# Modulation column sums through VectorE block transposes, and HGRN2 level scores placed by quadrant matmuls into one PSUM bank

A Trainium2 kernel in raw Bass, reviewed for correctness before it was run.

## The reference

~~~python
import math
import jax, jax.numpy as jnp
from jax import lax
import numpy as np
D_MODEL = 1024
BATCH = 1
SEQ = 512
DEPTH = 2
CHUNK = 64
Q_BLOCK = 128
HEAD_DIM = 64
SB_HEADS = 8
SW_Q_HEADS = 8
SW_KV_HEADS = 2
SW_WINDOW = 128
SW_WINDOW_CHUNKS = SW_WINDOW // CHUNK
SB_W = SB_HEADS * HEAD_DIM
SW_Q_W = SW_Q_HEADS * HEAD_DIM
SW_KV_W = SW_KV_HEADS * HEAD_DIM
AB_IN = 3 * SB_W + SW_Q_W + 2 * SW_KV_W
AB_MIX = SB_W + SW_Q_W
HG_DK = 128
HG_HEADS = D_MODEL // HG_DK
HG_DV = D_MODEL // HG_HEADS
HG_KEY = HG_HEADS * HG_DK
HG_VAL = HG_HEADS * HG_DV
HG_IN = 2 * HG_KEY + 2 * HG_VAL
D_FF = 2816
CONV_W = 3
EPS = 1e-6
N_EVEN = (DEPTH + 1) // 2
N_ODD = DEPTH // 2
kernel_name = "chunk_causal_stickbreak_swa_hgrn2_hybrid"
def rms_norm(x, g):
    xf = x.astype(jnp.float32)
    y = xf * lax.rsqrt(jnp.mean(xf * xf, axis=-1, keepdims=True) + EPS)
    return (y * g.astype(jnp.float32)).astype(x.dtype)
def modulate(h, shift, scale):
    return h * (1 + scale[:, None, :]) + shift[:, None, :]
def alibi_slopes(n):
    return jnp.exp2(-8.0 * jnp.arange(1, n + 1, dtype=jnp.float32) / n)
def stick_breaking_attention(q, k, v):
    b, s, h, d = q.shape
    nb = s // Q_BLOCK
    qf = q.astype(jnp.float32) * (d ** -0.5)
    kf = k.astype(jnp.float32)
    vf = v.astype(jnp.float32)
    qb = qf.reshape(b, nb, Q_BLOCK, h, d).transpose(1, 0, 3, 2, 4)
    key_pos = jnp.arange(s)
    def block(args):
        qblk, n = args
        z = jnp.einsum('bhqd,bshd->bhqs', qblk, kf)
        q_pos = n * Q_BLOCK + jnp.arange(Q_BLOCK)
        strict = key_pos[None, :] < q_pos[:, None]
        log_keep = jnp.where(strict, jax.nn.log_sigmoid(-z), 0.0)
        later = lax.cumsum(log_keep, axis=3, reverse=True) - log_keep
        wts = jnp.where(strict, jnp.exp(jax.nn.log_sigmoid(z) + later), 0.0)
        return jnp.einsum('bhqs,bshd->bqhd', wts, vf)
    out = lax.map(block, (qb, jnp.arange(nb)))
    return out.transpose(1, 0, 2, 3, 4).reshape(b, s, h * d)
def sliding_window_sink_attention(q, k, v, sinks):
    b, s, hq, d = q.shape
    hkv = k.shape[2]
    g = hq // hkv
    nb = s // Q_BLOCK
    qb = (q.astype(jnp.float32) * (d ** -0.5)).reshape(b, nb, Q_BLOCK, hkv, g, d)
    def band(t):
        tb = t.astype(jnp.float32).reshape(b, nb, Q_BLOCK, hkv, d)
        prev = jnp.pad(tb, ((0, 0), (1, 0), (0, 0), (0, 0), (0, 0)))[:, :-1]
        return jnp.concatenate([prev, tb], axis=2)
    kb, vb = band(k), band(v)
    logits = jnp.einsum('bnqkgd,bnskd->bnkgqs', qb, kb)
    qi = jnp.arange(Q_BLOCK)
    kj = jnp.arange(2 * Q_BLOCK)
    dist = qi[:, None] - (kj[None, :] - Q_BLOCK)
    chunk_gap = qi[:, None] // CHUNK - (kj[None, :] // CHUNK - Q_BLOCK // CHUNK)
    in_window = (chunk_gap >= 0) & (chunk_gap < SW_WINDOW_CHUNKS)
    valid = (jnp.arange(nb)[:, None, None] * Q_BLOCK + kj[None, None, :] - Q_BLOCK) >= 0
    mask = in_window[None] & valid
    slopes = alibi_slopes(hq).reshape(hkv, g)
    bias = -slopes[:, :, None, None] * jnp.abs(dist).astype(jnp.float32)
    logits = jnp.where(mask[None, :, None, None], logits + bias, -jnp.inf)
    sink = sinks.astype(jnp.float32).reshape(hkv, g)[None, None, :, :, None, None]
    m = jnp.maximum(jnp.max(logits, axis=-1, keepdims=True), sink)
    p = jnp.exp(logits - m)
    denom = jnp.sum(p, axis=-1, keepdims=True) + jnp.exp(sink - m)
    out = jnp.einsum('bnkgqs,bnskd->bnqkgd', p / denom, vb)
    return out.reshape(b, s, hq * d)
def stick_window_mixer(h, w_in, sinks, w_out):
    b, s, _ = h.shape
    proj = h @ w_in
    cuts = [int(v) for v in np.cumsum([SB_W, SB_W, SB_W, SW_Q_W, SW_KV_W])]
    sq, sk, sv, wq, wk, wv = jnp.split(proj, cuts, axis=-1)
    o_sb = stick_breaking_attention(sq.reshape(b, s, SB_HEADS, HEAD_DIM),
                                    sk.reshape(b, s, SB_HEADS, HEAD_DIM),
                                    sv.reshape(b, s, SB_HEADS, HEAD_DIM))
    o_sw = sliding_window_sink_attention(wq.reshape(b, s, SW_Q_HEADS, HEAD_DIM),
                                         wk.reshape(b, s, SW_KV_HEADS, HEAD_DIM),
                                         wv.reshape(b, s, SW_KV_HEADS, HEAD_DIM), sinks)
    o = jnp.concatenate([o_sb, o_sw], axis=-1).astype(h.dtype)
    return o @ w_out
def hgrn2_recurrence(q, k, v, log_f):
    b, s, h, dk = q.shape
    dv = v.shape[-1]
    nc = s // CHUNK
    def to_chunks(t):
        return t.reshape(b, nc, CHUNK, h, t.shape[-1]).transpose(1, 0, 3, 2, 4)
    causal = jnp.tril(jnp.ones((CHUNK, CHUNK), dtype=bool))
    def step(state, xs):
        qc, kc, vc, lfc = xs
        cum = jnp.cumsum(lfc, axis=2)
        o_inter = jnp.einsum('bhtk,bhkv->bhtv', qc * jnp.exp(cum), state)
        diff = cum[:, :, :, None, :] - cum[:, :, None, :, :]
        decay = jnp.exp(jnp.where(causal[:, :, None], diff, -jnp.inf))
        scores = jnp.einsum('bhtk,bhsk,bhtsk->bhts', qc, kc, decay)
        o = o_inter + jnp.einsum('bhts,bhsv->bhtv', scores, vc)
        last = cum[:, :, -1:, :]
        new_state = (jnp.exp(last[:, :, 0, :])[..., None] * state
                     + jnp.einsum('bhsk,bhsv->bhkv', kc * jnp.exp(last - cum), vc))
        return new_state, o
    s0 = jnp.zeros((b, h, dk, dv), jnp.float32)
    _, out = lax.scan(step, s0, (to_chunks(q), to_chunks(k), to_chunks(v), to_chunks(log_f)))
    return out.transpose(1, 0, 3, 2, 4).reshape(b, s, h, dv)
def hgrn2_mixer(h, w_in, lb, onorm_g, w_out):
    b, s, _ = h.shape
    proj = h @ w_in
    q, fr, i, g = jnp.split(proj, [HG_KEY, 2 * HG_KEY, 2 * HG_KEY + HG_VAL], axis=-1)
    lb = lb.astype(jnp.float32)
    log_f = jnp.logaddexp(jnp.log(lb), jnp.log1p(-lb) + jax.nn.log_sigmoid(fr.astype(jnp.float32)))
    k = -jnp.expm1(log_f)
    o = hgrn2_recurrence(q.astype(jnp.float32).reshape(b, s, HG_HEADS, HG_DK),
                         k.reshape(b, s, HG_HEADS, HG_DK),
                         i.astype(jnp.float32).reshape(b, s, HG_HEADS, HG_DV),
                         log_f.reshape(b, s, HG_HEADS, HG_DK))
    o = rms_norm(o, onorm_g) * jax.nn.silu(g.astype(jnp.float32).reshape(b, s, HG_HEADS, HG_DV))
    return o.reshape(b, s, HG_VAL).astype(h.dtype) @ w_out
def conv_ffn(h, w_gate, w_up, conv_w, conv_b, w_down):
    a = h @ w_gate
    a = lax.conv_general_dilated(a, conv_w[:, None, :], window_strides=(1,),
                                 padding=[(CONV_W - 1, 0)],
                                 dimension_numbers=('NWC', 'WIO', 'NWC'),
                                 feature_group_count=D_FF) + conv_b
    return (jax.nn.gelu(a) * (h @ w_up)) @ w_down
def setup_inputs(seed: int = 0) -> dict:
    key = jax.random.key(seed)
    ks = jax.random.split(key, 24)
    f32 = jnp.float32
    def nrm(k, shape, scale):
        return jax.random.normal(k, shape, f32) * scale
    return {
        "x": nrm(ks[0], (BATCH, SEQ, D_MODEL), 1.0),
        "c": nrm(ks[1], (BATCH, D_MODEL), 1.0),
        "ada_w": nrm(ks[2], (DEPTH, D_MODEL, 6 * D_MODEL), 0.5 * D_MODEL ** -0.5),
        "ada_b": nrm(ks[3], (DEPTH, 6 * D_MODEL), 0.01),
        "norm_mix_g": 1.0 + nrm(ks[4], (DEPTH, D_MODEL), 0.02),
        "norm_ffn_g": 1.0 + nrm(ks[5], (DEPTH, D_MODEL), 0.02),
        "ab_w_in": nrm(ks[6], (N_EVEN, D_MODEL, AB_IN), D_MODEL ** -0.5),
        "ab_sinks": nrm(ks[7], (N_EVEN, SW_Q_HEADS), 0.5),
        "ab_w_out": nrm(ks[8], (N_EVEN, AB_MIX, D_MODEL), AB_MIX ** -0.5),
        "hg_w_in": nrm(ks[9], (N_ODD, D_MODEL, HG_IN), D_MODEL ** -0.5),
        "hg_lb_gamma": nrm(ks[10], (DEPTH, HG_KEY), 1.0),
        "hg_onorm_g": 1.0 + nrm(ks[11], (N_ODD, HG_DV), 0.02),
        "hg_w_out": nrm(ks[12], (N_ODD, HG_VAL, D_MODEL), HG_VAL ** -0.5),
        "ffn_w_gate": nrm(ks[13], (DEPTH, D_MODEL, D_FF), D_MODEL ** -0.5),
        "ffn_w_up": nrm(ks[14], (DEPTH, D_MODEL, D_FF), D_MODEL ** -0.5),
        "ffn_conv_w": nrm(ks[15], (DEPTH, CONV_W, D_FF), CONV_W ** -0.5),
        "ffn_conv_b": nrm(ks[16], (DEPTH, D_FF), 0.01),
        "ffn_w_down": nrm(ks[17], (DEPTH, D_FF, D_MODEL), D_FF ** -0.5),
        "final_g": 1.0 + nrm(ks[18], (D_MODEL,), 0.02),
    }
def reference(x, c, ada_w, ada_b, norm_mix_g, norm_ffn_g, ab_w_in, ab_sinks, ab_w_out,
              hg_w_in, hg_lb_gamma, hg_onorm_g, hg_w_out, ffn_w_gate, ffn_w_up,
              ffn_conv_w, ffn_conv_b, ffn_w_down, final_g):
    lb_soft = jax.nn.softmax(hg_lb_gamma.astype(jnp.float32), axis=0)
    lb_all = jnp.cumsum(lb_soft, axis=0) - lb_soft[0]
    cond = jax.nn.silu(c)
    for l in range(DEPTH):
        mod = cond @ ada_w[l] + ada_b[l]
        sh1, sc1, g1, sh2, sc2, g2 = jnp.split(mod, 6, axis=-1)
        h = modulate(rms_norm(x, norm_mix_g[l]), sh1, sc1)
        j = l // 2
        if l % 2 == 0:
            y = stick_window_mixer(h, ab_w_in[j], ab_sinks[j], ab_w_out[j])
        else:
            y = hgrn2_mixer(h, hg_w_in[j], lb_all[l], hg_onorm_g[j], hg_w_out[j])
        x = x + g1[:, None, :] * y
        h = modulate(rms_norm(x, norm_ffn_g[l]), sh2, sc2)
        x = x + g2[:, None, :] * conv_ffn(h, ffn_w_gate[l], ffn_w_up[l], ffn_conv_w[l],
                                          ffn_conv_b[l], ffn_w_down[l])
    return rms_norm(x, final_g)
_drawn_inputs = setup_inputs
def setup_inputs(seed=0):
    import zlib
    import numpy as np
    out = dict(_drawn_inputs(seed))
    spreads = {}
    factors = {'ada_b': 3.217,
     'norm_mix_g': 6.092,
     'norm_ffn_g': 6.072,
     'ab_sinks': 8.0,
     'hg_onorm_g': 23.357,
     'ffn_conv_b': 8.0,
     'final_g': 8.262}
    for name, (base, spread) in spreads.items():
        noise = np.random.default_rng([zlib.crc32(name.encode()), seed]).standard_normal(out[name].shape)
        drawn = base * np.exp(spread * noise) if base else spread * noise
        out[name] = __import__('jax').numpy.asarray(drawn.astype(out[name].dtype))
    for name, factor in factors.items():
        out[name] = (out[name] * factor).astype(out[name].dtype)
    return out
~~~

## The kernel before

This version passed the check below.

Parts that the change does not touch are left out, as marked.

~~~python
from contextlib import ExitStack
import concourse.bass as bass
import numpy as np
from concourse import mybir
F32 = mybir.dt.float32
F32R = mybir.dt.float32r
U32 = mybir.dt.uint32
ALU = mybir.AluOpType
ACT = mybir.ActivationFunctionType
AX = mybir.AxisListType
P = 128
SEQ = 512
D = 1024
DC = D // P
TB = SEQ // P
DEPTH = 2
HEAD = 64
SB_HEADS = 8
SW_HEADS = 8
SW_GROUP = 4
CHUNK = 64
HG_HEADS = 8
D_FF = 2816
FB = D_FF // P
EPS = 1e-6
NEG = -1e30
BASE = 8
HALVES = (8, 16, 32, 64)
LEVELS = len(HALVES)
E_Q, E_K, E_TAIL, E_LEVEL = 0, 1, 2, 3
BELOW_ONE = 1.0 - 2.0 ** -24
CLAMP = 40.0
EXP_LN_SET = "natural_log_exp_and_others"
GELU_SET = "gelu_apprx_tanh_and_others"
MODS = 6
LAG = 2
KEEP_CLOCK = {1: 4, 2: 4, 3: 2}
LINE = 16
UNIT = 1024
SQ, SK, SV, WQ, WK, WV = 0, 4, 8, 12, 16, 17
QUAD = [SQ, SK, SV, WK]
STEPS0 = [
# ... lines 43 to 55 left out
U_FFN0 = U_OUT0 + DC
U_DOWN0 = U_FFN0 + 2 * FB
U_IN1 = U_DOWN0 + FB
U_OUT1 = U_IN1 + 4 * HG_HEADS
U_FFN1 = U_OUT1 + DC
U_DOWN1 = U_FFN1 + 2 * FB
U_END = U_DOWN1 + FB
HALF = FB // 2
ADA_SLOTS = 3
MOD_IN_UNIT0 = {SQ + 3: 2}
MOD_FROM = 3
GAP_MODS = (4, 9, 10, 11)
MOD_COLUMNS = [(), (), (), (0, 1), (2, 3), (4, 5), (6,), (7,)]
HEAD_BLOCKS = [2, 2, 2, 2, 2, 3, 3, 2]
MISC = (
    ["small", "first0", "first1"]
    + [f"V{b}" if kind == "T" else f"mod{MOD_IN_UNIT0[b]}" for kind, b in STEPS0
       if kind == "T" or kind == "u" and b in MOD_IN_UNIT0]
    + ["mod3", "norm1", "mod5", "mod6", "mod7", "mod8", "norm2"]
    + [name for p in range(HG_HEADS)
       for name in [f"key{p}", f"kv{p}", f"osq{p}"]]
    + ["norm3", "fin"]
)
MISC_AT = {name: i for i, name in enumerate(MISC)}
PAIRS = [U_OUT0, U_FFN0, U_IN1, U_OUT1, U_FFN1]
BEHIND_PAIR = {u + 2: i + 1 for i, u in enumerate(PAIRS)}
HALF_UNIT = UNIT // 2
# ... lines 83 to 85 left out
Z_OFF = [0, 512, 896, 1152]
Z_LEN = [SEQ - P * j for j in range(TB)]
Z_ALL = sum(Z_LEN)
LATER_FIRST = tuple(reversed(range(TB)))
def constant_tables():
    s = np.arange(P)[:, None]
    q = np.arange(P)[None, :]
    ident = np.eye(P)
    ones = np.ones((P, P))
    suffix = np.where(s >= q, -1.0, 0.0)
    strict = np.where(s < q, 0.0, NEG)
    bands = []
    for first in (-P, 0):
        gap = s // CHUNK - (q + first) // CHUNK
        bands.append(np.where((gap >= 0) & (gap < 2), -np.abs(s - (q + first)), NEG))
    tables = np.concatenate([ident, ones, suffix, -ones, strict] + bands * 2, axis=1)
    base = (s <= q) & (s // BASE == q // BASE)
    levels = np.zeros((P, LEVELS, 2 * P))
    n = np.arange(2 * P) % 64
    for j, half in enumerate(HALVES):
        start = (n // half) * 2 * half
        levels[:, j, :] = (s >= start) & (s < start + half)
    levels = np.concatenate([base, levels.reshape(P, -1)], axis=1)
    return tables.astype(np.float32), levels.astype(np.float32)
def trunk(nc, x, c, ada_w, ada_b, norm_mix_g, norm_ffn_g, ab_w_in, ab_sinks, ab_w_out, hg_w_in,
          hg_lb_gamma, hg_onorm_g, hg_w_out, ffn_w_gate, ffn_w_up, ffn_conv_w, ffn_conv_b,
          ffn_w_down, final_g, tables, level_masks, out):
    with ExitStack() as ctx:
        def sem(name):
            return ctx.enter_context(nc.semaphore(name))
        def sb(name, shape, dt=F32, scope=ctx):
            return scope.enter_context(nc.sbuf_tensor(name, shape, dt))
        def bank(name):
            return ctx.enter_context(nc.psum_tensor(name, [P, 512], F32))
        xT = sb("xT", [P, DC, SEQ])
        hT_hi = sb("hT_hi", [P, DC, SEQ], F32R)
        with ExitStack() as before:
            x_hat = sb("x_hat", [P, DC, SEQ], F32, before)
        hT_lo = sb("hT_lo", [P, DC, SEQ], F32R)
        w_raw = sb("w_raw", [P, 2, UNIT])
        w_hi = sb("w_hi", [P, 2, UNIT], F32R)
        w_lo = sb("w_lo", [P, 2, UNIT], F32R)
        ada_raw = sb("ada_raw", [P, ADA_SLOTS, UNIT])
        ada_sum = sb("ada_sum", [P, 4, UNIT])
        normed = sb("normed", [P, 2, SEQ + LINE])
        h32 = sb("h32", [P, 2, SEQ])
        square = sb("square", [P, 2, SEQ])
        sumsq = sb("sumsq", [P, SEQ])
        rstd = sb("rstd", [P, SEQ])
        table = sb("table", [P, 2 * P])
        ident, ones = table[:, 0:P], table[:, P:2 * P]
        small = sb("small", [P, 4, 96])
        mod = sb("mod", [P, DEPTH * MODS, DC])
        scale_g = sb("scale_g", [P, 4, DC])
        cond = sb("cond", [P, 3, DC])
        lower = sb("lower", [P, 3, DC])
        c_now = sb("c_now", [P, LINE])
# ... lines 143 to 173 left out
        with ExitStack() as s1:
            vT1 = sb("vT1", [P, SEQ], F32, s1)
            v_nat1 = sb("v_nat1", [P, TB, P], F32, s1)
            k_hg = sb("k_hg", [P, SEQ], F32, s1)
            q_hg = sb("q_hg", [P, SEQ], F32, s1)
            cum = sb("cum", [P, SEQ], F32, s1)
            decay = sb("decay", [P, SEQ], F32, s1)
            level_e = sb("level_e", [P, E_LEVEL + LEVELS, SEQ], F32, s1)
            level_k = sb("level_k", [P, LEVELS, SEQ], F32, s1)
            level_q = sb("level_q", [P, LEVELS, 2 * P], F32, s1)
            gate_o = sb("gate_o", [P, 2, SEQ], F32, s1)
            scores = sb("scores", [P, SEQ], F32, s1)
            states = sb("states", [P, 3, P], F32, s1)
            key_nat = sb("key_nat", [P, 3, P], F32, s1)
            masks = sb("masks", [P, P + LEVELS * 2 * P], F32, s1)
            oT1 = sb("oT1", [P, 2, SEQ], F32, s1)
            oT_hi = sb("oT_hi", [P, DC, SEQ], F32R, s1)
            oT_lo = sb("oT_lo", [P, DC, SEQ], F32R, s1)
            last_dec = sb("last_dec", [P, 2, TB], F32, s1)
        starts = rstd
        fin_rstd = rstd
        k_odd = [h32[:, 0, :], h32[:, 1, :], square[:, 0, :], square[:, 1, :]]
        q_odd = [normed[:, 0, LINE:LINE + SEQ], normed[:, 1, LINE:LINE + SEQ], sumsq[:], rstd[:]]
        base_k, base_q = ada_raw[:, 2, 0:SEQ], ada_raw[:, 2, SEQ:2 * SEQ]
        tail_k = ada_raw[:, 0, 0:SEQ]
        q_dec = ada_raw[:, 1, :].rearrange("p (a n) -> p a n", a=2)
        gated_hi, gated_lo = [], []
# ... lines 201 to 252 left out
        unit_mm = sem("unit_mm")
        proj_free = [sem("proj_free0"), sem("proj_free1")]
        misc_full = sem("misc_full")
        misc_free = sem("misc_free")
        small_clear = sem("small_clear")
        act_chain = sem("act_chain")
        dve_chain = sem("dve_chain")
        tables_ready = sem("tables_ready")
        small_ready = sem("small_ready")
        cond_exp = sem("cond_exp")
        cond_ready = sem("cond_ready")
        ada_used = sem("ada_used")
        sum_dve = sem("sum_dve")
        mod_ready = sem("mod_ready")
        gap_full = sem("gap_full")
        gap_free = sem("gap_free")
        xt_full = sem("xt_full")
        x_new = sem("x_new")
        sq_done = sem("sq_done")
        ss_done = sem("ss_done")
        rstd_done = sem("rstd_done")
        normed_done = sem("normed_done")
        h_hi = sem("h_hi")
        h_lo = sem("h_lo")
        tile_ready = sem("tile_ready")
# ... lines 278 to 367 left out
        def _(sp):
            def slot_free(u):
                sp.wait_ge(lo_done, u - 1 - len(QUAD))
            def load(slot, dst_shape, src):
                a, b = dst_shape
                sp.dma_start(w_raw[:, slot, :].rearrange("p (a b) -> p a b", a=a, b=b),
                             src).then_inc(raw_in[slot], 16)
            def columns(w, at, n=P):
                return w[:, bass.ds(at, n)].rearrange("(k p) n -> p k n", p=P)
# ... lines 377 to 472 left out
        def _(act):
# ... lines 474 to 813 left out
            act.wait_ge(fin_sum, 1)
            nc.scalar.activation(fin_rstd[:, 0:TB], misc[:, 0:TB], ACT.Ln, bias=EPS, scale=1.0 / D).then_inc(fin_log, 1)
            act.wait_ge(fin_log, 1)
            nc.scalar.activation(fin_rstd[:, 0:TB], fin_rstd[:, 0:TB], ACT.Exp, scale=-0.5).then_inc(rstd_done, 1)
            act.wait_ge(rstd_done, 4)
            for i in range(TB):
# ... lines 820 to 828 left out
        def _(dve):
# ... lines 830 to 838 left out
            def quad_split(u):
                dve.wait_ge(hi_done, u + 1)
                hi, lo = (w_hi[:, u, :], w_lo[:, u, :]) if u < 2 else (quad_hi[u % 2], quad_lo[u % 2])
                nc.vector.tensor_tensor(lo, w_raw[:, u % 2, :], hi.bitcast(F32), ALU.subtract).then_inc(quad_low, 1)
            def split_first(u):
                dve.wait_ge(half_hi, BEHIND_PAIR[u])
# ... lines 845 to 850 left out
            def add_squares(n, dc):
                if 0 < dc < DC - 2:
                    dve.wait_ge(sq_done, 8 * (n - 1) + dc + 1)
                    if 5 * (n - 1) + dc - 1:
                        dve.wait_ge(ss_done, 5 * (n - 1) + dc - 1)
                    nc.vector.tensor_tensor(sumsq[:], sumsq[:], square[:, dc % 2, :], ALU.add).then_inc(ss_done, 1)
            def normalise(n):
                base = h_base[f"norm{n}"]
# ... lines 859 to 861 left out
                for dc in range(DC + 1):
                    if dc < DC:
                        if dc >= 2:
                            dve.wait_ge(h_lo, base + dc - 1)
                        nc.vector.scalar_tensor_tensor(out=normed[:, dc % 2, 2:2 + SEQ], in0=xT[:, dc, :],
                                                       scalar=scale_g[:, n, dc:dc + 1], in1=rstd[:],
                                                       op0=ALU.mult, op1=ALU.mult).then_inc(normed_done, 1)
                    if dc:
                        d = dc - 1
                        dve.wait_ge(h_hi, base + d + 1)
                        nc.vector.scalar_tensor_tensor(out=hT_lo[:, d, :], in0=normed[:, d % 2, 2:2 + SEQ],
                                                       scalar=shift[:, d:d + 1], in1=hT_hi[:, d, :].bitcast(F32),
                                                       op0=ALU.add, op1=ALU.subtract).then_inc(h_lo, 1)
            def low(base, dc, src):
                dve.wait_ge(h_hi, base + dc + 1)
                nc.vector.tensor_tensor(hT_lo[:, dc, :], src, hT_hi[:, dc, :].bitcast(F32), ALU.subtract
                                        ).then_inc(h_lo, 1)
            def mod_group(g):
                bias = bias_col[:, g * DC:(g + 1) * DC]
                dve.wait_ge(misc_full, MISC_AT[f"mod{g}"] + 1)
                nc.vector.tensor_tensor(mod[:, g, :], misc[:, 0:DC], bias, ALU.add).then_inc(misc_free, 1)
                dve.wait_ge(misc_free, MISC_AT[f"mod{g}"] + 1)
                if g % 3 == 1:
                    nc.vector.scalar_tensor_tensor(out=scale_g[:, g // 3, :], in0=mod[:, g, :], scalar=1.0,
                                                   in1=norm_g[g // 3], op0=ALU.add, op1=ALU.mult
                                                   ).then_inc(mod_ready, 1)
            def gap_mod(g, bank):
                at = GAP_MODS.index(g) + 1
                dve.wait_ge(gap_full, at)
                nc.vector.tensor_tensor(mod[:, g, :], bank[:, 0:DC], bias_col[:, g * DC:(g + 1) * DC], ALU.add
                                        ).then_inc(gap_free, 1)
# ... lines 893 to 897 left out
            dve.wait_ge(table_in, 16)
            nc.vector.tensor_copy(ident_r[:], ident).then_inc(gp_done, 1)
            for h in range(SW_HEADS):
                nc.vector.tensor_scalar(slope_r[:, h, :], ident, 2.0 ** (-8.0 * (h + 1) / SW_HEADS), None,
# ... lines 902 to 905 left out
            link(nc.vector.reciprocal(cond[:, 0, :], cond[:, 1, :]))
            nc.vector.tensor_tensor(cond[:, 2, :], c_col, cond[:, 0, :], ALU.mult).then_inc(cond_ready, 1)
            dve.wait_ge(cond_ready, 1)
            def first_block(h, i):
# ... lines 910 to 912 left out
                if i == 0:
                    nc.vector.tensor_scalar(acc, raw, scale, None, ALU.mult).then_inc(first_used, 1)
                else:
                    dve.wait_ge(first_used, DC * h + i)
                    nc.vector.scalar_tensor_tensor(out=acc, in0=raw, scalar=scale, in1=acc, op0=ALU.mult,
                                                   op1=ALU.add).then_inc(first_used, 1)
            def first_columns(h):
                dcs = slice(HALVES0 * h, HALVES0 * (h + 1))
                dve.wait_ge(misc_full, MISC_AT[f"first{h}"] + 1)
                nc.vector.tensor_tensor(mod[:, 0:2, dcs], misc[:, 0:DC].rearrange("p (g k) -> p g k", g=2),
                                        bias_col[:, 0:2 * DC].rearrange("p (g k) -> p g k", g=2)[:, :, dcs], ALU.add
                                        ).then_inc(misc_free, 1)
                dve.wait_ge(misc_free, MISC_AT[f"first{h}"] + 1)
                nc.vector.scalar_tensor_tensor(out=scale_g[:, 0, dcs], in0=mod[:, 1, dcs], scalar=1.0,
                                               in1=norm_g[0][:, dcs], op0=ALU.add, op1=ALU.mult
                                               ).then_inc(first_mods, 1)
            def first_low(dc):
                h = dc // HALVES0
                if dc % HALVES0 == 0:
# ... lines 932 to 935 left out
                    nc.vector.tensor_scalar(normed[:, 0, 2:2 + SEQ], x_hat[:, dc, :], scale_g[:, 0, dc:dc + 1],
                                            mod[:, 0, dc:dc + 1], ALU.mult, ALU.add).then_inc(first_normed, 1)
                    dve.wait_ge(first_normed, h + 1)
                else:
                    dve.wait_ge(normed_done, dc - h)
                dve.wait_ge(h_hi, dc + 1)
                nc.vector.tensor_tensor(hT_lo[:, dc, :], normed[:, dc % 2, 2:2 + SEQ], hT_hi[:, dc, :].bitcast(F32),
                                        ALU.subtract).then_inc(h_lo, 1)
            def ada_block(g, k):
                j = g * DC + k
                m = j - 2 * DC
                dve.wait_ge(ada_in[m % ADA_SLOTS], 16 * (m // ADA_SLOTS + 1))
                raw = ada_raw[:, m % ADA_SLOTS, :]
                acc, scale = ada_sum[:, g % 4, :], cond[:, 2, k:k + 1]
                if k == 0:
                    if g >= 6:
                        if g - 4 in GAP_MODS:
                            dve.wait_ge(gap_full, GAP_MODS.index(g - 4) + 1)
                        else:
                            dve.wait_ge(misc_full, MISC_AT[f"mod{g - 4}"] + 1)
                    nc.vector.tensor_scalar(acc, raw, scale, None, ALU.mult).then_inc(ada_used, 1)
                else:
                    dve.wait_ge(ada_used, m)
                    nc.vector.scalar_tensor_tensor(out=acc, in0=raw, scalar=scale, in1=acc, op0=ALU.mult,
                                                   op1=ALU.add).then_inc(ada_used, 1)
            ada_next = [2 * DC]
            def ada_blocks(n):
                for j in range(ada_next[0], ada_next[0] + n):
                    ada_block(*divmod(j, DC))
                ada_next[0] += n
            for i in range(DC):
                first_block(0, i)
            dve.wait_ge(misc_free, MISC_AT["small"] + 1)
            nc.vector.tensor_tensor(lower[:, 0, :], gamma[0], gamma[1], ALU.subtract).then_inc(small_ready, 1)
            quad_split(0)
            first_columns(0)
            first_low(0)
            quad_split(1)
# ... lines 974 to 981 left out
            first_low(HALVES0)
            quad_split(3)
            for dc in range(HALVES0 + 1, DC):
                first_low(dc)
            dve.wait_ge(lower_exp, 1)
            link(nc.vector.tensor_scalar(lower[:, 0, :], lower[:, 1, :], 1.0, None, ALU.add))
            link(nc.vector.reciprocal(lower[:, 1, :], lower[:, 0, :]))
            link(nc.vector.tensor_scalar(lower[:, 2, :], lower[:, 1, :], -1.0, 1.0, ALU.mult, ALU.add))
            dve.wait_ge(const_in, 16)
            dve.wait_ge(bands_in, 16)
            link(nc.vector.tensor_copy(table_r[:], table2))
            dve.wait_ge(xt_full, DC)
            def clear_keys(pairs_of_heads):
                for hp in pairs_of_heads:
                    nc.vector.memset(k_sb[HEAD:P, hp, :], 0.0).then_inc(k_clear, 1)
                    nc.vector.memset(k_odd[hp][0:HEAD, :], 0.0).then_inc(k_clear, 1)
            clear_keys(range(0, 1))
            def clear_queries():
                for hp in range(4):
                    nc.vector.memset(q_sw[HEAD:P, hp, :], 0.0).then_inc(q_clear, 1)
                    nc.vector.memset(q_odd[hp][0:HEAD, :], 0.0).then_inc(q_clear, 1)
            def window_max(h):
                s = h % 3
                for b in range(TB):
                    z, lo, _, n = window_block(b, s)
# ... lines 1007 to 1024 left out
            def window_out(h):
                dve.wait_ge(pv_done, SB_HEADS + h + 1)
                nc.vector.tensor_copy(oT0[:, 4 + h // 2, :], obank[:]).then_inc(o_free, 1)
            u = len(QUAD)
            for kind, b in STEPS0:
# ... lines 1030 to 1039 left out
                elif kind == "u":
                    if b != WQ + 3:
                        split(u + 2, u % 2)
                    if b >= WQ:
                        dve.wait_ge(unit_mm, u + 1)
                        src = proj[u % 2]
                        if b == WV:
                            dve.wait_ge(misc_full, MISC_AT["V0"] + 1)
                            nc.vector.tensor_copy(vT0[:, 0, :], src[:]).then_inc(proj_free[u % 2], 1)
                        else:
                            hp = b - WQ
# ... lines 1051 to 1081 left out
                elif kind == "C":
                    dve.wait_ge(pv_done, b + 1)
                    nc.vector.tensor_copy(oT0[:, b // 2, :], obank[:]).then_inc(o_free, 1)
            window_norm(1)
            window_copy(0)
# ... lines 1087 to 1104 left out
            def out_units(u0, n, gate):
                for o in range(DC):
# ... lines 1107 to 1113 left out
                    nc.vector.scalar_tensor_tensor(out=xT[:, o, :], in0=banks[o % 4][:],
                                                   scalar=mod[:, gate, o:o + 1], in1=xT[:, o, :],
                                                   op0=ALU.mult, op1=ALU.add).then_inc(x_new, 1)
                    add_squares(n, o)
                    if n == 1 and o < DC - 2:
# ... lines 1119 to 1131 left out
            def ffn(layer, u0, base, first_block, blocks):
                lc = chain[0]
                def one(f, with_block=False):
# ... lines 1135 to 1157 left out
                    split(u + 3, 1)
                    dve.wait_ge(gp_hi, base + f + 1)
                    at = gated_lo[layer][:, bass.ds(f, 1), :].rearrange("p a n -> p (a n)")
                    hi = gated_hi[layer][:, bass.ds(f, 1), :].rearrange("p a n -> p (a n)")
# ... lines 1162 to 1169 left out
            def down(u0, n, gate, last=False):
                def final_scale(dc):
                    dve.wait_ge(x_new, 8 * n + dc + 1)
                    nc.vector.tensor_scalar(fin_x[dc], xT[:, dc, :], fin_g[:, dc:dc + 1], None, ALU.mult
                                            ).then_inc(fin_y, 1)
                def half_out(half, u):
                    for q in range(4):
                        dc = 4 * half + q
                        if q < 3:
                            dve.wait_ge(down_full, 3 * (n - 2 + half) + q + 1)
                        else:
                            dve.wait_ge(unit_mm, u)
                        nc.vector.scalar_tensor_tensor(out=xT[:, dc, :], in0=down_banks[half][q][:],
                                                       scalar=mod[:, gate, dc:dc + 1], in1=xT[:, dc, :],
                                                       op0=ALU.mult, op1=ALU.add).then_inc(x_new, 1)
                        if last and half:
                            if q == 1:
# ... lines 1187 to 1245 left out
            for h in range(HG_HEADS + 1):
# ... lines 1247 to 1258 left out
                if h < HG_HEADS:
                    dve.wait_ge(unit_mm, u + 1)
                    nc.vector.tensor_scalar(f_tile, proj[0][:], CLAMP, None, ALU.min).then_inc(f_clamped, 1)
                    if h:
                        split(u + 2, 0)
                    else:
                        split_second(u + 2)
                if h:
# ... lines 1267 to 1269 left out
                    nc.vector.copy_predicated(scores[:].rearrange("p (t n) -> p t n", t=TB), m,
                                              zb[0][:].rearrange("p (t n) -> p t n", t=TB)
                                              ).then_inc(score_done, 1)
                if h < HG_HEADS:
                    dve.wait_ge(fexp_done, h + 1)
# ... lines 1275 to 1282 left out
                                                 ).then_inc(cum_done, 1)
                    dve.wait_ge(cum_done, h + 1)
                    v = cum[:].rearrange("p (b r) -> p b r", r=BASE)
                    mid = v[:, :, BASE // 2 - 1:BASE // 2].to_broadcast([P, SEQ // BASE, BASE])
                    nc.vector.tensor_tensor(level_e[:, E_Q, :].rearrange("p (b r) -> p b r", r=BASE), v, mid,
                                            ALU.subtract)
                    v = cum[:].rearrange("p (t n) -> p t n", n=P)
                    nc.vector.tensor_tensor(level_e[:, E_TAIL, :].rearrange("p (t n) -> p t n", n=P),
                                            v[:, :, P - 1:P].to_broadcast([P, TB, P]), v, ALU.subtract
                                            ).then_inc(diff_done, 1)
                if h:
                    dve.wait_ge(lev_full, p + 1)
                    for j in range(LEVELS):
                        half = HALVES[j]
                        _, dst = halves(scores[:], j)
                        src = zb[1 + j // 2][:, 256 * (j % 2):256 * (j % 2) + 256].rearrange("p (b r) -> p b r", r=half)
                        m = masks[:, P + 2 * P * j:P + 2 * P * (j + 1)].bitcast(U32).rearrange("p (b r) -> p b r", r=half)
                        dve.wait_ge(score_done, (LEVELS + 1) * p + j + 1)
                        nc.vector.copy_predicated(dst, m, src).then_inc(score_done, 1)
                    dve.wait_ge(misc_full, MISC_AT[f"kv{p}"] + 1)
                    link(nc.vector.tensor_copy(states[:, 0, :], misc[:, 0:P]))
                    link(nc.vector.scalar_tensor_tensor(
                        out=states[:, 1, :], in0=states[:, 0, :], scalar=last_dec[:, p % 2, 1:2],
                        in1=misc[:, P:2 * P], op0=ALU.mult, op1=ALU.add))
                    nc.vector.scalar_tensor_tensor(
                        out=states[:, 2, :], in0=states[:, 1, :], scalar=last_dec[:, p % 2, 2:3],
                        in1=misc[:, 2 * P:3 * P], op0=ALU.mult, op1=ALU.add).then_inc(misc_free, 1)
                if h < HG_HEADS:
                    for j in range(LEVELS):
                        a, b, mid, to_mid, from_mid = level_views(j)
                        nc.vector.tensor_tensor(to_mid, mid, a, ALU.subtract)
                        last = nc.vector.tensor_tensor(from_mid, b, mid, ALU.subtract)
                    last.then_inc(diff_done, 1)
                    if h:
                        split(u + 3, 1)
                    if not h:
                        nc.vector.memset(level_k[:], 0.0).then_inc(hg_clear, 1)
                        nc.vector.memset(scores[:], 0.0).then_inc(hg_clear, 1)
                        split(u + 4, 0)
                        gap_mod(9, obank)
                        dve.wait_ge(hg_clear, 2)
                    dve.wait_ge(hq_ready, h + 1)
                    dve.wait_ge(dec_done, h + 1)
                    nc.vector.tensor_tensor(q_dec[:, h % 2, :], q_hg[:], decay[:], ALU.mult)
                    nc.vector.tensor_copy(last_dec[:, h % 2, :],
                                          decay[:].rearrange("p (t n) -> p t n", n=P)[:, :, P - 1])
                    dve.wait_ge(level_exp, 4 * h + 3)
                    nc.vector.tensor_tensor(base_k, level_e[:, E_K, :], k_hg[:], ALU.mult)
                    nc.vector.tensor_tensor(base_q, level_e[:, E_Q, :], q_hg[:], ALU.mult)
# ... lines 1332 to 1356 left out
        def _(pe):
# ... lines 1358 to 1360 left out
            def misc_wait(name):
                if MISC_AT[name]:
                    pe.wait_ge(misc_free, MISC_AT[name])
            def parts_ready(u, k=0):
                behind_pair = isinstance(u, int) and u in BEHIND_PAIR
# ... lines 1366 to 1413 left out
            def norm_sum(n):
                pe.wait_ge(ss_done, 5 * n)
                misc_wait(f"norm{n}")
                mm(misc[:], ones, sumsq[:], start=True)
                for s in range(2):
                    pe.wait_ge(sq_done, 8 * (n - 1) + 7 + s)
                    last = mm(misc[:], ones, square[:, s, :], stop=(s == 1))
                last.then_inc(misc_full, 1)
                if n == 3:
                    gap_columns(11, obank)
                for _ in range(KEEP_CLOCK.get(n, 0)):
                    mm(zb[2][:], ones, sumsq[:], True, True)
            def gap_columns(g, bank):
                pe.wait_ge(ada_used, DC * (g - 1))
                for dc in range(DC):
                    last = mm(bank[:, dc:dc + 1], ada_sum[:, g % 4, dc * P:(dc + 1) * P], ones[:, 0:1], True, True)
                last.then_inc(gap_full, 1)
            def mod_columns(g, k):
                bank, full = (obank, gap_full) if g in GAP_MODS else (misc, misc_full)
                if k == MOD_FROM:
                    pe.wait_ge(ada_used, DC * (g - 1))
                    if g not in GAP_MODS:
                        misc_wait(f"mod{g}")
                for dc in MOD_COLUMNS[k]:
                    last = mm(bank[:, dc:dc + 1], ada_sum[:, g % 4, dc * P:(dc + 1) * P], ones[:, 0:1],
                              True, True)
                    if dc == DC - 1:
                        last.then_inc(full, 1)
            def small_transposes():
                for i in range(4):
                    last = nc.tensor.transpose(misc[:, 96 * i:96 * (i + 1)], small_nat[0:96, i, :], ident[0:96, 0:96])
                last.then_inc(misc_full, 1)
            def x_transpose(i, dc):
                return nc.tensor.transpose(x_banks[dc][:, i * P:(i + 1) * P], x_nat[:, i, dc * P:(dc + 1) * P], ident)
            def first_sums(h):
                for g in range(2):
                    for dc in range(HALVES0):
                        col, at = HALVES0 * g + dc, slice(g * 512 + dc * P, g * 512 + (dc + 1) * P)
                        last = mm(misc[:, col:col + 1], ada_sum[:, h, at], ones[:, 0:1],
                                  start=True, stop=True)
                last.then_inc(misc_full, 1)
            def quad(h):
                his = (w_hi[:, 0, :], w_hi[:, 1, :]) if h == 0 else quad_hi
                los = (w_lo[:, 0, :], w_lo[:, 1, :]) if h == 0 else quad_lo
                def weights_at(parts, i, k):
                    return parts[i // 2][:, 512 * (i % 2) + k * P:512 * (i % 2) + (k + 1) * P]
                dc = HALVES0 * h
# ... lines 1461 to 1504 left out
            for dc in range(DC):
                if dc == DC - 1:
                    pe.wait_ge(unit_new, 1)
                for i in range(TB):
                    last = nc.tensor.transpose(unit_banks[dc][:, i * P:(i + 1) * P],
                                               x_unit[i][:, dc * P:(dc + 1) * P], ident)
                last.then_inc(unit_full, 1)
            x_columns(range(0, 3))
            pe.wait_ge(unit_new, 5)
# ... lines 1514 to 1656 left out
            def out_units(u0, n):
# ... lines 1658 to 1664 left out
                norm_sum(n)
            def ffn(layer, u0, base, h_from):
                pe.wait_ge(proj_free[0], FREE0_FFN[layer])
                pe.wait_ge(gp_done, base + 1)
                unit_pair(u0, h_from)
                def one(f):
                    pe.wait_ge(proj_free[0], FREE0_FFN[layer] + f)
                    unit(u0 + 2 * f, 0, proj[0][:])
                    pe.wait_ge(gp_done, base + f + 1)
                    unit(u0 + 2 * f + 1, 1, proj[1][:])
                one(1)
                with pe.Fori(2, FB) as f:
                    one(f)
            def down(layer, u0, n):
# ... lines 1679 to 1694 left out
                def last_two(u, slot, block, banks):
                    for q, part in ((0, 0), (1, 0), (0, 1), (1, 1), (2, 0), (3, 0), (2, 1), (3, 1)):
# ... lines 1697 to 1711 left out
                        elif part == 1:
                            last.then_inc(down_full, 1)
                def final_sums(src, first=False):
                    if first:
                        misc_wait("fin")
                        pe.wait_ge(misc_free, MISC_AT["fin"] + 1)
                    for i in range(TB):
                        last = mm(misc[:, i:i + 1], src[:, i * P:(i + 1) * P], ones[:, 0:1], start=first and i == 0)
# ... lines 1720 to 1740 left out
                if layer:
                    pe.wait_ge(fin_y, 4)
                    pe.wait_ge(gap_free, len(GAP_MODS))
                    misc_wait("fin")
                    final_transposes(0, range(TB - 1), range(4)).then_inc(fin_full, 1)
                    final_transposes(0, range(TB - 1, TB), range(4)).then_inc(misc_full, 1)
                last_two(u0 + FB - 2, 0, FB - 4, down_banks[1])
                if not layer:
# ... lines 1749 to 1759 left out
                for i in range(2, TB):
                    final_transposes(1, range(i, i + 1), range(4, DC)).then_inc(fin_full, 1)
            out_units(U_OUT0, 1)
            ffn(0, U_FFN0, 0, h_base["norm1"])
            down(0, U_DOWN0, 2)
            def head_scores(p):
                pe.wait_ge(lq_done, p + 1)
                misc_wait(f"key{p}")
                for t in range(TB - 1):
                    last = nc.tensor.transpose(misc[:, t * P:(t + 1) * P], tail_k[:, t * P:(t + 1) * P], ident)
                last.then_inc(misc_full, 1)
                if p:
                    pe.wait_ge(score_done, (LEVELS + 1) * p)
                for t in range(TB):
                    at = slice(t * P, (t + 1) * P)
                    last = mm(zb[0][:, at], base_k[:, at], base_q[:, at], True, True)
                last.then_inc(base_full, 1)
                for j in range(LEVELS):
                    for t in range(TB):
                        lo = 256 * (j % 2) + 64 * t
                        last = mm(zb[1 + j // 2][:, lo:lo + 64], level_k[:, j, t * P:(t + 1) * P],
                                  level_q[:, j, 64 * t:64 * t + 64], True, True)
                last.then_inc(lev_full, 1)
                pe.wait_ge(hvn_ready, p + 1)
                misc_wait(f"kv{p}")
                for t in range(TB - 1):
                    last = mm(misc[:, t * P:(t + 1) * P], key_nat[:, t, :], v_nat1[:, t, :], True, True)
                last.then_inc(misc_full, 1)
            def head_values(p):
                pe.wait_ge(score_done, (LEVELS + 1) * (p + 1))
                pe.wait_ge(misc_free, MISC_AT[f"kv{p}"] + 1)
                if p:
                    pe.wait_ge(ho_free, p)
                else:
                    pe.wait_ge(gap_free, GAP_MODS.index(9) + 1)
                for t in range(TB):
                    at = slice(t * P, (t + 1) * P)
                    last = mm(obank[:, at], v_nat1[:, t, :], scores[:, at], start=(t == 0), stop=(t == 0))
                    if t:
                        last = mm(obank[:, at], states[:, t - 1, :], q_dec[:, p % 2, at], stop=True)
                last.then_inc(ho_full, 1)
            def head_square_sum(p):
                pe.wait_ge(osq_done, p + 1)
                misc_wait(f"osq{p}")
                mm(misc[:], ones, square[:, 0, :], True, True).then_inc(misc_full, 1)
            pe.wait_ge(proj_free[0], FREE0_IN1)
            for h in range(HG_HEADS):
# ... lines 1807 to 1843 left out
_INS = ["x", "c", "ada_w", "ada_b", "norm_mix_g", "norm_ffn_g", "ab_w_in", "ab_sinks", "ab_w_out",
        "hg_w_in", "hg_lb_gamma", "hg_onorm_g", "hg_w_out", "ffn_w_gate", "ffn_w_up", "ffn_conv_w",
        "ffn_conv_b", "ffn_w_down", "final_g"]
def kernel(**inputs):
# ... lines 1848 to 1853 left out
    args = [nc.dram_tensor(name, a.shape, mybir.dt.from_np(a.dtype), kind="ExternalInput").ap()
            for name, a in arrays.items()]
    result = nc.dram_tensor("result", (1, SEQ, D), F32, kind="ExternalOutput").ap()
# ... lines 1857 to 1860 left out
~~~

## The change

Each adaLN group used to be summed over partitions by eight one-column matmuls. Now VectorE transposes the accumulator in 32×32 blocks and reduces it to 32 columns, and four small matmuls against a "same row" selector finish the sum, so the accumulators need only two slots. In the HGRN2 heads, the score levels 16, 32 and 64 are written straight to their final places in `zb[0]` over 32-row base blocks. One predicated copy then moves them, and only the level of 8 still goes through a packed bank, so VectorE does two copies per head instead of five.

~~~diff
--- before.py
+++ after.py
@@ -26,8 +26,10 @@
 NEG = -1e30
 BASE = 8
 HALVES = (8, 16, 32, 64)
 LEVELS = len(HALVES)
+PACKED = 1
+SCORE_COPIES = PACKED + 1
 E_Q, E_K, E_TAIL, E_LEVEL = 0, 1, 2, 3
 BELOW_ONE = 1.0 - 2.0 ** -24
 CLAMP = 40.0
 EXP_LN_SET = "natural_log_exp_and_others"
@@ -64,9 +66,11 @@
 ADA_SLOTS = 3
 MOD_IN_UNIT0 = {SQ + 3: 2}
 MOD_FROM = 3
 GAP_MODS = (4, 9, 10, 11)
-MOD_COLUMNS = [(), (), (), (0, 1), (2, 3), (4, 5), (6,), (7,)]
+QUADRANT = 32
+ACC_SLOTS = 2
+TURNED, FOLDS = 2, 3
 HEAD_BLOCKS = [2, 2, 2, 2, 2, 3, 3, 2]
 MISC = (
     ["small", "first0", "first1"]
     + [f"V{b}" if kind == "T" else f"mod{MOD_IN_UNIT0[b]}" for kind, b in STEPS0
@@ -98,15 +102,17 @@
     for first in (-P, 0):
         gap = s // CHUNK - (q + first) // CHUNK
         bands.append(np.where((gap >= 0) & (gap < 2), -np.abs(s - (q + first)), NEG))
     tables = np.concatenate([ident, ones, suffix, -ones, strict] + bands * 2, axis=1)
-    base = (s <= q) & (s // BASE == q // BASE)
-    levels = np.zeros((P, LEVELS, 2 * P))
+    placed = (s <= q) & (s // BASE == q // BASE)
+    for half in HALVES[PACKED:]:
+        placed |= (s // (2 * half) == q // (2 * half)) & (s // half % 2 == 0) & (q // half % 2 == 1)
+    levels = np.zeros((P, PACKED, 2 * P))
     n = np.arange(2 * P) % 64
-    for j, half in enumerate(HALVES):
+    for j, half in enumerate(HALVES[:PACKED]):
         start = (n // half) * 2 * half
         levels[:, j, :] = (s >= start) & (s < start + half)
-    levels = np.concatenate([base, levels.reshape(P, -1)], axis=1)
+    levels = np.concatenate([placed, levels.reshape(P, -1)], axis=1)
     return tables.astype(np.float32), levels.astype(np.float32)
 def trunk(nc, x, c, ada_w, ada_b, norm_mix_g, norm_ffn_g, ab_w_in, ab_sinks, ab_w_out, hg_w_in,
           hg_lb_gamma, hg_onorm_g, hg_w_out, ffn_w_gate, ffn_w_up, ffn_conv_w, ffn_conv_b,
           ffn_w_down, final_g, tables, level_masks, out):
@@ -126,8 +132,13 @@
         w_hi = sb("w_hi", [P, 2, UNIT], F32R)
         w_lo = sb("w_lo", [P, 2, UNIT], F32R)
         ada_raw = sb("ada_raw", [P, ADA_SLOTS, UNIT])
         ada_sum = sb("ada_sum", [P, 4, UNIT])
+        turned = ada_sum[:, TURNED, :]
+        same_row = ada_sum[:, FOLDS, 0:QUADRANT]
+        def folded(g):
+            at = QUADRANT * (1 + g % 8)
+            return ada_sum[:, FOLDS, at:at + QUADRANT]
         normed = sb("normed", [P, 2, SEQ + LINE])
         h32 = sb("h32", [P, 2, SEQ])
         square = sb("square", [P, 2, SEQ])
         sumsq = sb("sumsq", [P, SEQ])
@@ -184,9 +195,9 @@
             gate_o = sb("gate_o", [P, 2, SEQ], F32, s1)
             scores = sb("scores", [P, SEQ], F32, s1)
             states = sb("states", [P, 3, P], F32, s1)
             key_nat = sb("key_nat", [P, 3, P], F32, s1)
-            masks = sb("masks", [P, P + LEVELS * 2 * P], F32, s1)
+            masks = sb("masks", [P, P + PACKED * 2 * P], F32, s1)
             oT1 = sb("oT1", [P, 2, SEQ], F32, s1)
             oT_hi = sb("oT_hi", [P, DC, SEQ], F32R, s1)
             oT_lo = sb("oT_lo", [P, DC, SEQ], F32R, s1)
             last_dec = sb("last_dec", [P, 2, TB], F32, s1)
@@ -261,8 +272,11 @@
         small_ready = sem("small_ready")
         cond_exp = sem("cond_exp")
         cond_ready = sem("cond_ready")
         ada_used = sem("ada_used")
+        ada_turned = sem("ada_turned")
+        ada_folded = sem("ada_folded")
+        rows_ready = sem("rows_ready")
         sum_dve = sem("sum_dve")
         mod_ready = sem("mod_ready")
         gap_full = sem("gap_full")
         gap_free = sem("gap_free")
@@ -945,20 +959,27 @@
                 j = g * DC + k
                 m = j - 2 * DC
                 dve.wait_ge(ada_in[m % ADA_SLOTS], 16 * (m // ADA_SLOTS + 1))
                 raw = ada_raw[:, m % ADA_SLOTS, :]
-                acc, scale = ada_sum[:, g % 4, :], cond[:, 2, k:k + 1]
+                acc, scale = ada_sum[:, g % ACC_SLOTS, :], cond[:, 2, k:k + 1]
                 if k == 0:
-                    if g >= 6:
-                        if g - 4 in GAP_MODS:
-                            dve.wait_ge(gap_full, GAP_MODS.index(g - 4) + 1)
-                        else:
-                            dve.wait_ge(misc_full, MISC_AT[f"mod{g - 4}"] + 1)
+                    if g >= 2 + ACC_SLOTS:
+                        dve.wait_ge(ada_turned, g - 1 - ACC_SLOTS)
                     nc.vector.tensor_scalar(acc, raw, scale, None, ALU.mult).then_inc(ada_used, 1)
                 else:
                     dve.wait_ge(ada_used, m)
                     nc.vector.scalar_tensor_tensor(out=acc, in0=raw, scalar=scale, in1=acc, op0=ALU.mult,
                                                    op1=ALU.add).then_inc(ada_used, 1)
+                if k == DC - 1:
+                    fold(g, acc, m)
+            def fold(g, acc, m):
+                dve.wait_ge(ada_used, m + 1)
+                if g > 2:
+                    dve.wait_ge(ada_folded, g - 2)
+                nc.vector.transpose(turned, acc).then_inc(ada_turned, 1)
+                dve.wait_ge(ada_turned, g - 1)
+                nc.vector.tensor_reduce(folded(g), turned.rearrange("p (b r) -> p b r", r=QUADRANT), AX.X, ALU.add
+                                        ).then_inc(ada_folded, 1)
             ada_next = [2 * DC]
             def ada_blocks(n):
                 for j in range(ada_next[0], ada_next[0] + n):
                     ada_block(*divmod(j, DC))
@@ -990,8 +1011,11 @@
             dve.wait_ge(const_in, 16)
             dve.wait_ge(bands_in, 16)
             link(nc.vector.tensor_copy(table_r[:], table2))
             dve.wait_ge(xt_full, DC)
+            dve.wait_ge(unit_full, DC)
+            nc.vector.tensor_reduce(same_row, ident.rearrange("p (q i) -> p i q", i=QUADRANT), AX.X, ALU.add
+                                    ).then_inc(rows_ready, 1)
             def clear_keys(pairs_of_heads):
                 for hp in pairs_of_heads:
                     nc.vector.memset(k_sb[HEAD:P, hp, :], 0.0).then_inc(k_clear, 1)
                     nc.vector.memset(k_odd[hp][0:HEAD, :], 0.0).then_inc(k_clear, 1)
@@ -1291,14 +1315,14 @@
                                             v[:, :, P - 1:P].to_broadcast([P, TB, P]), v, ALU.subtract
                                             ).then_inc(diff_done, 1)
                 if h:
                     dve.wait_ge(lev_full, p + 1)
-                    for j in range(LEVELS):
+                    for j in range(PACKED):
                         half = HALVES[j]
                         _, dst = halves(scores[:], j)
-                        src = zb[1 + j // 2][:, 256 * (j % 2):256 * (j % 2) + 256].rearrange("p (b r) -> p b r", r=half)
+                        src = zb[1][:, 256 * j:256 * j + 256].rearrange("p (b r) -> p b r", r=half)
                         m = masks[:, P + 2 * P * j:P + 2 * P * (j + 1)].bitcast(U32).rearrange("p (b r) -> p b r", r=half)
-                        dve.wait_ge(score_done, (LEVELS + 1) * p + j + 1)
+                        dve.wait_ge(score_done, SCORE_COPIES * p + j + 1)
                         nc.vector.copy_predicated(dst, m, src).then_inc(score_done, 1)
                     dve.wait_ge(misc_full, MISC_AT[f"kv{p}"] + 1)
                     link(nc.vector.tensor_copy(states[:, 0, :], misc[:, 0:P]))
                     link(nc.vector.scalar_tensor_tensor(
@@ -1315,9 +1339,9 @@
                     last.then_inc(diff_done, 1)
                     if h:
                         split(u + 3, 1)
                     if not h:
-                        nc.vector.memset(level_k[:], 0.0).then_inc(hg_clear, 1)
+                        nc.vector.memset(level_k[:, 0:PACKED, :], 0.0).then_inc(hg_clear, 1)
                         nc.vector.memset(scores[:], 0.0).then_inc(hg_clear, 1)
                         split(u + 4, 0)
                         gap_mod(9, obank)
                         dve.wait_ge(hg_clear, 2)
@@ -1422,24 +1446,22 @@
                 if n == 3:
                     gap_columns(11, obank)
                 for _ in range(KEEP_CLOCK.get(n, 0)):
                     mm(zb[2][:], ones, sumsq[:], True, True)
+            def columns_of(g, bank, full):
+                pe.wait_ge(rows_ready, 1)
+                pe.wait_ge(ada_folded, g - 1)
+                parts = folded(g).rearrange("p (k a) -> p a k", a=P // QUADRANT)
+                for a in range(P // QUADRANT):
+                    last = mm(bank[a * QUADRANT:(a + 1) * QUADRANT, 0:DC], same_row, parts[:, a, :], True, True)
+                last.then_inc(full, 1)
             def gap_columns(g, bank):
-                pe.wait_ge(ada_used, DC * (g - 1))
-                for dc in range(DC):
-                    last = mm(bank[:, dc:dc + 1], ada_sum[:, g % 4, dc * P:(dc + 1) * P], ones[:, 0:1], True, True)
-                last.then_inc(gap_full, 1)
+                columns_of(g, bank, gap_full)
             def mod_columns(g, k):
-                bank, full = (obank, gap_full) if g in GAP_MODS else (misc, misc_full)
                 if k == MOD_FROM:
-                    pe.wait_ge(ada_used, DC * (g - 1))
                     if g not in GAP_MODS:
                         misc_wait(f"mod{g}")
-                for dc in MOD_COLUMNS[k]:
-                    last = mm(bank[:, dc:dc + 1], ada_sum[:, g % 4, dc * P:(dc + 1) * P], ones[:, 0:1],
-                              True, True)
-                    if dc == DC - 1:
-                        last.then_inc(full, 1)
+                    columns_of(g, *((obank, gap_full) if g in GAP_MODS else (misc, misc_full)))
             def small_transposes():
                 for i in range(4):
                     last = nc.tensor.transpose(misc[:, 96 * i:96 * (i + 1)], small_nat[0:96, i, :], ident[0:96, 0:96])
                 last.then_inc(misc_full, 1)
@@ -1768,26 +1790,39 @@
                 for t in range(TB - 1):
                     last = nc.tensor.transpose(misc[:, t * P:(t + 1) * P], tail_k[:, t * P:(t + 1) * P], ident)
                 last.then_inc(misc_full, 1)
                 if p:
-                    pe.wait_ge(score_done, (LEVELS + 1) * p)
+                    pe.wait_ge(score_done, SCORE_COPIES * p)
                 for t in range(TB):
-                    at = slice(t * P, (t + 1) * P)
-                    last = mm(zb[0][:, at], base_k[:, at], base_q[:, at], True, True)
+                    for row in range(0, P, QUADRANT):
+                        at = slice(t * P + row, t * P + row + QUADRANT)
+                        mm(zb[0][row:row + QUADRANT, at], base_k[:, at], base_q[:, at], True, True)
+                for j in range(PACKED, LEVELS):
+                    half = HALVES[j]
+                    for t in range(TB):
+                        for row in range(0, P, min(half, QUADRANT)):
+                            if row // half % 2 == 0:
+                                n = min(half, QUADRANT)
+                                to = t * P + row // half * half + half
+                                q_at = 64 * t + row // (2 * half) * half
+                                last = mm(zb[0][row:row + n, to:to + half], level_k[:, j, t * P + row:t * P + row + n],
+                                          level_q[:, j, q_at:q_at + half], True, True)
                 last.then_inc(base_full, 1)
-                for j in range(LEVELS):
+                for j in range(PACKED):
                     for t in range(TB):
-                        lo = 256 * (j % 2) + 64 * t
-                        last = mm(zb[1 + j // 2][:, lo:lo + 64], level_k[:, j, t * P:(t + 1) * P],
-                                  level_q[:, j, 64 * t:64 * t + 64], True, True)
+                        for row in range(0, P, QUADRANT):
+                            at, q_at = t * P + row, 64 * t + row // 2
+                            last = mm(zb[1][row:row + QUADRANT, q_at:q_at + QUADRANT // 2],
+                                      level_k[:, j, at:at + QUADRANT], level_q[:, j, q_at:q_at + QUADRANT // 2],
+                                      True, True)
                 last.then_inc(lev_full, 1)
                 pe.wait_ge(hvn_ready, p + 1)
                 misc_wait(f"kv{p}")
                 for t in range(TB - 1):
                     last = mm(misc[:, t * P:(t + 1) * P], key_nat[:, t, :], v_nat1[:, t, :], True, True)
                 last.then_inc(misc_full, 1)
             def head_values(p):
-                pe.wait_ge(score_done, (LEVELS + 1) * (p + 1))
+                pe.wait_ge(score_done, SCORE_COPIES * (p + 1))
                 pe.wait_ge(misc_free, MISC_AT[f"kv{p}"] + 1)
                 if p:
                     pe.wait_ge(ho_free, p)
                 else:
~~~

## The check

The check is the build for the chip, then a run in the instruction-level simulator with its race detector on. The run must end, and the outputs must be finite and agree with the reference within bounds. The ways it can end:

A. it passes
B. a data race: two accesses to the same memory (SBUF, PSUM or DRAM) that nothing orders, a PSUM bank conflict among them
C. a semaphore race: a wait that different increments can meet, or an increment or clear that is not ordered with a wait and can change what the wait sees
D. deadlock or hang: instructions wait on each other for ever, whether the build finds the cycle, the simulator stops, or the run times out
E. NaN or inf turns up in an output or on the way
F. wrong values: finite, but they differ from the reference by more than the check allows
G. a read of memory that was never written or still holds another tile's data, or an access out of bounds
H. the build refuses the kernel: no space, an operand or instruction that the hardware rules do not allow, or a check of the builder such as low-precision accumulation
I. the chip stops the program with an error

## The review, before the run

**Fold algebra.** The VectorE transpose works on independent 32×32 blocks (Trainium skill, VectorE page). After the reduce, `folded[32q+r, b]` is therefore quadrant q's partial sum of column 32b+r. `same_row[p, i]` is 1 where p % 32 == i. With `"p (k a) -> p a k"`, b = 4k+a, so `bank[32a+i, k]` receives column 128k+32a+i, which is `mod[p, k]`. Correct.

**Accumulator slots.** `acc` is slot g % 2.
- For g ≥ 4, the wait `ada_turned >= g-3` names the transpose of g-2, since fold(g) is increment g-1.
- g=2 and g=3 overwrite the slots read by `first_sums`. `first_columns(h)` waits on `misc_full` for those reads and should precede them on VectorE; the call for h=1 is in left-out lines.
- Inside `fold`, the transpose waits for `ada_used >= m+1` and for the previous reduce (`ada_folded >= g-2`). The reduce waits for `ada_turned >= g-1`. All counts agree over g=2..11.

**`folded` ring.** There are eight places in columns 32 to 287, clear of `same_row`. g=10 reuses g=2's place and g=11 reuses g=3's. VectorE has by then consumed mod2 and mod3 through `misc_full` in `mod_group`. Removing the old `g-4` waits does not expose these places.

**`same_row`.** It is written once, after `xt_full` and `unit_full >= 8`; the PE loop increments `unit_full` exactly eight times. PE waits on `rows_ready` and `ada_folded >= g-1`. VectorE produces both before it needs anything from that PE step, so no cycle appears. Early aliases of `ada_sum` are in lines not shown. The added `unit_full` wait covers PE's transposes of `x_unit`, the likeliest alias.

**Score placement.**
- Base blocks write rows and columns [32r, 32r+32).
- Half 16 uses rows 0, 32, 64, 96 with M=16 and columns row+16..row+31.
- Half 32 uses rows 0 and 64.
- Half 64 uses rows 0 and 32 with columns 64..127.
- `q_at` gives 64t+row//2 for half 16, 64t+{0,32} for half 32 and 64t for half 64, matching the packed `level_q`.

The half-16 result overwrites part of a base block. PE completes matmuls in order, and `KEEP_CLOCK` already rewrote `zb[2]` without waits. Each matmul starts its own group, and a start clears bits rather than data (skill, PSUM page), so neighbouring columns survive. The old base loop relied on the same thing.

**Masks.** `placed` is base plus levels 16, 32 and 64; the packed mask is level 8. For packed column n, the required keys lie in quadrant n//16, which is exactly the block written to `zb[1]`.

**Unwritten places.** The blocks below the diagonal of `zb[0]`, and most of the packed part of `zb[1]`, are no longer written per head but are still streamed by `copy_predicated`. Earlier phases, such as the 512-column transposes and down projections, should have filled these banks with finite data. The mask discards it.

**`level_k`.** Only level 0 is cleared. Levels 1 to 3 are read only at first-half keys, which are written every head. Level 0 reads 32-wide slices and needs its clear.

**Counts.** `score_done` rises by 2 per head. The waits are `2p`, `2p+1` and `2(p+1)`. `base_full` sits on the last level-64 matmul and `lev_full` on the last packed one. Each increments once per head, and PE order covers everything before it. `lq_done` already gated all these operands.

**Banks.** VectorE may read `zb[0]` while PE writes `zb[1]`, which are different banks. The next head waits for both copies.

**Least trust.** The column-tiled fp32 matmuls with output starting at partitions 32, 64 and 96 deserve the least trust. The skill's TensorE page allows starts 0/32/64/96, but the `mm` helper is not shown and the builder could be stricter. Second is an unseen alias of `ada_sum`, or an unseen use of `MOD_COLUMNS` or `LEVELS + 1`.

Chances: A 71%, B 7%, C 1%, D 4%, E 2%, F 4%, G 3%, H 7%, I 1%.

Forecast: A

## The result

The version passed the check. It also gave the right result on a Trainium2 chip.

## Which parts matter

Each of these was run through the same check:

- the change without its part at lines 961 to 994 (from `ada_next = [2 * DC]`) of the kernel before: deadlocked ("DeadlockException: Deadlock detected! / simulate(): machine quiescent with 9 timeline(s) still parked — deadlock: /   core 0 I-110: parked on SemWait { wait: SyncWait { sync_type: semaphore, id: 154, ant_name: Some("lo_done"), wait_mode: sem_ge_imm, wait_value: Some(12), wait_reg: None }, receive_overhead_ns: 0 }")

## Why

The run passed and the chip gave the right result. The places below had most room to fail.

**The fold chain on VectorE.** Groups 2 to 11 pass through `fold`. Group g's transpose is increment g-1 of `ada_turned`, and its reduce is increment g-1 of `ada_folded`.
- `dve.wait_ge(ada_turned, g - 1 - ACC_SLOTS)` asks for 1 at g=4, the transpose of group 2, which last read slot 0.
- `dve.wait_ge(ada_folded, g - 2)` keeps `turned` until the previous reduce has read it.

PE no longer reads the accumulators of groups 2 to 11, so two slots are enough.

**The run with a part left out.** By line count, `fold` and its call go in before line 961, and the `same_row` reduce goes in before line 994. Without them `ada_turned`, `ada_folded` and `rows_ready` have no increment in the printed code. In code order VectorE should raise `rows_ready` before the `STEPS0` loop. PE's `pe.wait_ge(rows_ready, 1)` in `columns_of` comes later, at the first mod group, and nothing meets it. VectorE also has its own unmet wait at `ada_block(4, 0)`.

The printed wait, `lo_done` at 12, is what `slot_free` asks for at u=17. That is consistent with a stall further down. Which engine stopped first is not shown, since one of nine parked timelines is printed. The run shows that the part is needed as a whole, and does not test each wait inside it.

**The `folded` ring.** Ten groups share eight places, so groups 10 and 11 reuse those of 2 and 3. VectorE has waited on `misc_full` for PE's reads of those in `mod_group`, if that call comes first in its stream; the order is in left-out lines. A ring of one place would let a later reduce overwrite columns PE had not read (not run).

**The column algebra.** VectorE's transpose works in 32×32 blocks, as the Trainium skill's VectorE page says. After the reduce, partition 32q+r holds quadrant q's sum for column 32b+r. `same_row` adds the four partitions of equal p % 32. With b = 4k+a, the output lands at `bank[32a+i, k]`, which is `mod[p, k]`. Swapping `(k a)` for `(a k)` would give finite wrong values (not run).

**Output partitions.** In the placed loop, half 16 keeps rows 0, 32, 64 and 96, half 32 keeps 0 and 64, and half 64 keeps 0 and 32. All are legal column-tile starts by the skill's TensorE page. Half 8 would have needed rows 16, 48, 80 and 112, which are not; `PACKED = 1` leaves it in the packed bank.

**Overwriting inside `zb[0]`.** The half-16 matmuls rewrite a corner of each base block. Base matmuls are issued first and matmuls complete in program order. Each has start set, so it overwrites and adds nothing. The base mask within 8-blocks never selects that corner; the level term of `placed` does.

**Places not written per head.** Below the 32-row diagonal blocks, for instance rows 32 to 63 and columns 0 to 31, `zb[0]` keeps older bytes. `placed` requires s <= q or a first-half key against a second-half query, so it is zero there. In `zb[1]`, packed columns 16r to 16r+15 select keys only in quadrant r, the block written.

**Counts.** VectorE raises `score_done` twice per head, and the waits are 2p, 2p+1 and 2(p+1). Had `head_values` kept `LEVELS + 1`, head 0 would wait for 5 where its own copies give 2 (not run).

**Not settled.** Whether `dve.wait_ge(unit_full, DC)` is needed beside `dve.wait_ge(xt_full, DC)` was not run. The safety of clearing only level 0 of `level_k` rests on writes in left-out lines; the correct outputs support it.

## On a chip

This version also gave the right result on a Trainium2 chip, so for the inputs run there the result is not left open by the simulator pass. Engine timing on other runs stays open: the skill's PSUM page says overlapping accesses of two engines to one bank and quadrant raise an error, with mostly wrong data for the reads and most of the ScalarE or VectorE writes dropped unless they collide only with a read, and here the semaphores and the choice of separate banks in the code are what prevent that.

## The review in hindsight

The forecast of A was right. It rested largely on counting: `score_done` at two increments per head against 2p, 2p+1 and 2(p+1), `ada_turned` and `ada_folded` at g-1 after group g, and the row and column starts of every placed matmul.

Some steps were assertions. "Earlier phases, such as the 512-column transposes and down projections, should have filled these banks with finite data" was not tied to a printed line. The mask argument beside it, that the discarded positions are never selected, is the part that can be checked. "Levels 1 to 3 are read only at first-half keys, which are written every head" joins a fact of the printed loop to a write in left-out lines.

The review listed the legal starts 0/32/64/96 but did not draw the reason for the packed level: half 8 would have needed output starts at row 16 and three other illegal rows. That is a likely reason why the change stops at `PACKED = 1`.

## What to carry to other kernels

When a full-height matmul is cut into pieces, list every output start partition; the skill's TensorE page allows 0, 32, 64 and 96. Then check that the positions no longer written are never selected by the mask that reads the bank, and that earlier phases have filled them with finite data, since `copy_predicated` still streams them. When the number of copies per trip changes, recount every wait on their semaphore, on all engines. When a new producer stage is put between two engines, check that each new wait has an increment that comes before it; the run without that stage deadlocked, and its one printed wait was on `lo_done`, a semaphore the change does not touch.
